# A change to a kernel

A Trainium2 kernel in raw Bass. Each change is traced through the code before it is run; then its result is given, and at the end why.

## The inputs

From the reference program:

~~~python
D_MODEL = 2048
BATCH = 1
SEQ = 512
DEPTH = 2
DEC_BATCH = 1
DEC_SEQ = 64
PAST_LEN = 512
CHUNK = 64
Q_BLOCK = 128
N_A_LAYERS = DEPTH // 2
N_B_LAYERS = DEPTH - N_A_LAYERS
FOX_HEADS = 16
FOX_HEAD_DIM = D_MODEL // FOX_HEADS
FOX_WIDTH = FOX_HEADS * FOX_HEAD_DIM
FOX_IN = 4 * FOX_WIDTH + FOX_HEADS
FOX_FORGET_BIAS = 3.0
MLA_HEADS = 16
Q_LORA_RANK = 512
KV_LORA_RANK = 512
QK_NOPE_DIM = 128
QK_ROPE_DIM = 64
V_HEAD_DIM = 128
MLA_WIDTH = MLA_HEADS * V_HEAD_DIM
MLA_IN = Q_LORA_RANK + MLA_WIDTH
MLA_SCALE = (QK_NOPE_DIM + QK_ROPE_DIM) ** -0.5
FOX_SCALE = FOX_HEAD_DIM ** -0.5
ROPE_THETA = 10000.0
NORM_EPS = 1e-6
NEG_INF = -1e30
kernel_name = 'yoco_fox_mla_streaming_encoder'
~~~

The reference program's inputs, by name, type and shape:

~~~text
x_prompt: float32 [1, 512, 2048]
x_sample: float32 [1, 64, 2048]
cache_fox_k: float32 [1, 1, 512, 16, 128]
cache_fox_v: float32 [1, 1, 512, 16, 128]
cache_fox_logf: float32 [1, 1, 512, 16]
cache_mla_ckv: float32 [1, 512, 512]
cache_mla_krope: float32 [1, 512, 64]
fox_norm_g: float32 [1, 2048]
fox_w_in: float32 [1, 2048, 8208]
fox_b_f: float32 [1, 16]
fox_q_norm_g: float32 [1, 128]
fox_k_norm_g: float32 [1, 128]
fox_w_out: float32 [1, 2048, 2048]
kv_norm_g: float32 [2048]
mla_w_dkv: float32 [2048, 576]
mla_ckv_norm_g: float32 [512]
mla_krope_norm_g: float32 [64]
mla_w_ukv: float32 [512, 16, 256]
mla_knope_norm_g: float32 [128]
mla_norm_g: float32 [1, 2048]
mla_w_in: float32 [1, 2048, 2560]
mla_qa_norm_g: float32 [1, 512]
mla_w_uq: float32 [1, 512, 16, 192]
mla_qnope_norm_g: float32 [1, 128]
mla_qrope_norm_g: float32 [1, 64]
mla_w_out: float32 [1, 2048, 2048]
~~~

## The kernel

This version passes the check below. Parts that the changes do not touch are left out, as marked.

~~~python
from contextlib import ExitStack
import numpy as np
import concourse.bass as bass
from concourse import mybir
F32 = mybir.dt.float32
F32R = mybir.dt.float32r
BF16 = mybir.dt.bfloat16
ALU = mybir.AluOpType
ACT = mybir.ActivationFunctionType
AX = mybir.AxisListType
P = 128
D_MODEL, SEQ, NEW, PAST = 2048, 512, 64, 512
# ... lines 13 to 21 left out
NT = SEQ // P
TT = NT + 1
SM = NT
KT = D_MODEL // P
LT = LAT // P
UK = 2
# ... lines 28 to 32 left out
    def __init__(self, sem, per=1, unit=1, credit=0, ahead=0):
        self.sem, self.per, self.unit, self.credit, self.ahead = sem, per, unit, credit, ahead
    def grant(self, eng):
        eng.sem_inc(self.sem, self.credit * self.unit)
    def wait(self, eng, step, k):
        v = (step * self.per + k + self.credit + self.ahead) * self.unit
        if not isinstance(v, int) or v > 0:
            eng.wait_ge(self.sem, v)
# ... lines 41 to 53 left out
class Core:
    def __init__(self, nc, ctx, dram):
# ... lines 56 to 61 left out
        self.bank = [ctx.enter_context(nc.psum_tensor(f"bank{b}", [P, 512], F32)) for b in range(8)]
        self.used = []
# ... lines 64 to 75 left out
    def sem(self, name, per=1, unit=1, credit=0, ahead=0):
        handle = self.nc.alloc_semaphore(name)
        self.used.append(handle)
# ... lines 79 to 88 left out
class Gemm:
    def __init__(self, c, tag, src, steps_, units, kk, n, raw, act, gain, place, slots=2, wplace=None):
        self.slots = slots
        self.c, self.src, self.steps, self.units, self.kk, self.n, self.raws = c, src, steps_, units, kk, n, raw
        self.hi, self.lo, self.smp = act
        self.gain = gain
        assert units % raw == 0 or raw >= units * steps_
        self.raw = [place(f"{tag}_raw{i}", [P, kk, n]) for i in range(raw)]
        place = wplace or place
        self.whi = [place(f"{tag}_whi{i}", [P, kk, n], F32R) for i in range(slots)]
        self.wlo = [place(f"{tag}_wlo{i}", [P, kk, n], F32R) for i in range(slots)]
        self.arrived = [c.sem(f"{tag}_arrived{i}", units // raw, 16) for i in range(raw)]
        self.w_hi = c.sem(f"{tag}_w_hi", units)
        self.w_lo = c.sem(f"{tag}_w_lo", units)
        self.used = c.sem(f"{tag}_used", units)
        self.done = c.sem(f"{tag}_done", NT)
    def load(self, eng, h, u):
        self.w_lo.wait(eng, h, u - self.raws + 1)
        eng.dma_start(self.raw[u % self.raws][:], self.src[h, u]).then_inc(self.arrived[u % self.raws].sem, 16)
    def make_hi(self, eng, h, u):
        self.arrived[u % self.raws].wait(eng, h, u // self.raws + 1)
        self.used.wait(eng, h, u - self.slots + 1)
        raw, hi = self.raw[u % self.raws], self.whi[u % self.slots]
        if self.gain is None:
            op = eng.activation(hi[:], raw[:], ACT.Copy)
        else:
            for k in range(self.kk):
                K = u * self.kk + k
                op = eng.activation(hi[:, k, :], raw[:, k, :], ACT.Copy, scale=self.gain[:, K:K + 1])
        op.then_inc(self.w_hi.sem, 1)
    def make_lo(self, eng, h, u):
        self.w_hi.wait(eng, h, u + 1)
        raw, hi, lo = self.raw[u % self.raws], self.whi[u % self.slots], self.wlo[u % self.slots]
        hi32 = hi[:].bitcast(F32)
        if self.gain is None:
            op = eng.tensor_tensor(lo[:], raw[:], hi32, ALU.subtract)
        else:
            for k in range(self.kk):
                K = u * self.kk + k
                op = eng.scalar_tensor_tensor(lo[:, k, :], raw[:, k, :], self.gain[:, K:K + 1], hi32[:, k, :],
                                              ALU.mult, ALU.subtract)
        op.then_inc(self.w_lo.sem, 1)
    def multiply(self, eng, h, u, t):
        out = self.c.bank[t][:, 0:self.n]
        whi, wlo = self.whi[u % self.slots], self.wlo[u % self.slots]
        first, last = u == 0, u == self.units - 1
        for k in range(self.kk):
            K = u * self.kk + k
            if t < SM:
                a_hi, a_lo = self.hi[:, K, t * P:(t + 1) * P], self.lo[:, K, t * P:(t + 1) * P]
                pairs = [(a_hi, whi), (a_hi, wlo), (a_lo, whi)]
            else:
                pairs = [(self.smp[:, K, :], whi), (self.smp[:, K, :], wlo)]
            for i, (a, w) in enumerate(pairs):
                op = eng.matmul(out, a, w[:, k, :], start=(first and k == 0 and i == 0),
                                stop=(last and k == self.kk - 1 and i == len(pairs) - 1))
        if t == SM:
            op.then_inc(self.used.sem, 1)
        elif last:
            op.then_inc(self.done.sem, 1)
def three(hi_a, lo_a, hi_b, lo_b):
    return [(hi_a, hi_b), (hi_a, lo_b), (lo_a, hi_b)]
class Transposer:
    def __init__(self, c, tag, src, act, ident, kt, banks=(0, 1, 2, 3), smp_banks=(4, 5), order=None):
        self.banks, self.smp_banks, self.order = banks, smp_banks, order
        self.c, self.src, self.ident, self.kt = c, src, ident, kt
        self.hi, self.lo, self.smp = act
# ... lines 156 to 171 left out
    def views(self, b, ks, s):
        if not s:
            k = ks[0]
            return self.c.bank[b][:, :], self.hi[:, k, :], self.lo[:, k, :]
        src = self.c.bank[b][:, 0:4 * NEW].rearrange("p (k t) -> p k t", k=4)
        return src, self.smp[:, ks[0]:ks[0] + 4, 0:NEW], self.smp[:, ks[0]:ks[0] + 4, NEW:2 * NEW]
    def pe(self, eng, part=slice(None)):
# ... lines 179 to 190 left out
    def act(self, eng, part=slice(None)):
        for i, b, ks, s, _ in self.jobs()[part]:
            src, hi, lo = self.views(b, ks, s)
            eng.wait_ge(self.turned.sem, i + 1)
            eng.activation(hi, src, ACT.Copy).then_inc(self.hi_out.sem, 1)
    def dve(self, eng, part=slice(None)):
        for i, b, ks, s, _ in self.jobs()[part]:
            src, hi, lo = self.views(b, ks, s)
            eng.wait_ge(self.hi_out.sem, i + 1)
            eng.tensor_tensor(lo, src, hi.bitcast(F32), ALU.subtract).then_inc(self.lo_out.sem, 1)
class Front:
    AHEAD = {0: (1,), 6: (2, 3), 11: (4, 5), 16: (6, 7)}
    FORGET = {0: (0,), 1: (1,), 2: (2, 3), 3: (4, 5), 4: (6, 7)}
    UNITS = KT // UK
    def __init__(self, c, K, H, free_at):
        self.c, self.K = c, K
        self.hi, self.lo, self.smp = K.act
        self.xt = [c.at(f"a_xt{u}", [P, UK, SEQ + NEW], F32, c.Y + u * 4608) for u in range(self.UNITS)]
# ... lines 209 to 213 left out
        self.sq = [place(f"a_sq{i}", [P, UK, SEQ + NEW]) for i in range(2)]
        self.acc, self.sum = place("a_acc", [P, UK, SEQ + NEW]), place("a_sum", [P, SEQ + NEW])
        self.wf, self.wfs = place("a_wf", [P, KT, HEADS]), place("a_wfs", [P, KT, 48], F32R)
        self.rb = place("a_rb", [P, TT, HEADS])
        assert place.cur[0] <= H.scratch_end
        place = c.packer(free_at)
        self.lf = place("a_lf", [HEADS, TIME])
        self.ss, self.half = place("a_ss", [P, TT]), place("a_half", [P, TT])
# ... lines 222 to 227 stand in the diff
        self.zero, self.decay_out = s("a_zero"), s("a_decay_out")
        self.f_mm, self.f_mv, self.f_sum = s("a_f_mm"), s("a_f_mv"), s("a_f_sum")
        self.ss_mm, self.ss_out, self.root, self.rows = s("a_ss_mm"), s("a_ss_out"), s("a_root"), s("a_rows")
        self.row_mm, self.scaled = s("a_row_mm"), s("a_scaled")
# ... lines 232 to 239 stand in the diff
            if u == 1:
                sp.dma_start(self.wf[:], d["w_f"]).then_inc(self.wf_in.sem, 16)
        sp.dma_start(K.ident[:], d["ident"]).then_inc(self.consts.sem, 16)
        for dst, name in K.loads:
# ... lines 244 to 253 left out
    def pool(self, pool):
        pool.memset(self.ss[:], 1.0).then_inc(self.zero.sem, 1)
        pool.memset(self.half[:], -0.5).then_inc(self.zero.sem, 1)
        pool.memset(self.wfs[:].bitcast(F32), 0.0).then_inc(self.zero.sem, 1)
        pool.wait_ge(self.added.sem, self.UNITS - 1)
        pool.wait_ge(self.zero.sem, 3)
# ... lines 260 to 265 stand in the diff
        act_.activation(self.hi[:, k, :], self.xt[u][:, :, 0:SEQ], ACT.Copy)
        act_.activation(self.smp[:, k, 0:NEW], self.xt[u][:, :, SEQ:], ACT.Copy).then_inc(self.x_hi.sem, 1)
    def act_square(self, act_, u):
        if u >= 2:
            act_.wait_ge(self.added.sem, max(u - 2, 1))
        act_.activation(self.sq[u % 2][:], self.xt[u][:], ACT.Square).then_inc(self.squared.sem, 1)
# ... lines 272 to 279 left out
        act_.activation(self.fbs[:, 0, :], b[6][0:HEADS, NEW:2 * NEW], ACT.Copy).then_inc(self.f_mv.sem, 1)
        act_.activation(self.fbs[:, 1, :], b[6][32:32 + HEADS, 0:NEW], ACT.Copy).then_inc(self.f_mv.sem, 1)
        act_.activation(self.fbs[:, 2, :], b[6][32:32 + HEADS, NEW:2 * NEW], ACT.Copy).then_inc(self.f_mv.sem, 1)
    def act_soft(self, act_):
        act_.wait_ge(self.f_sum.sem, 6)
# ... lines 285 to 290 stand in the diff
        dve.tensor_tensor(self.lo[:, k, :], self.xt[u][:, :, 0:SEQ], self.hi[:, k, :].bitcast(F32), ALU.subtract)
        dve.tensor_tensor(self.smp[:, k, NEW:2 * NEW], self.xt[u][:, :, SEQ:], self.smp[:, k, 0:NEW].bitcast(F32),
                          ALU.subtract).then_inc(self.x_lo.sem, 1)
    def dve_add(self, dve, u):
        dve.wait_ge(self.squared.sem, u + 1)
# ... lines 296 to 300 left out
        if u == self.UNITS - 1:
            dve.wait_ge(self.added.sem, u)
            dve.tensor_tensor(self.sum[:], self.acc[:, 0, :], self.acc[:, 1, :], ALU.add).then_inc(self.added.sem, 1)
    def dve_forget_weights(self, dve):
        gain = self.K.g_fox[:].rearrange("p (k o) -> p k o", o=1).broadcast_to([P, KT, HEADS])
        dve.wait_ge(self.wf_in.sem, 16)
        dve.tensor_tensor(self.wf[:], self.wf[:], gain, ALU.mult).then_inc(self.wf_g.sem, 1)
        dve.wait_ge(self.wf_hi.sem, 1)
        dve.tensor_tensor(self.wfs[:, :, 32:48], self.wf[:], self.wfs[:, :, 0:HEADS].bitcast(F32),
                          ALU.subtract).then_inc(self.wf_lo.sem, 1)
# ... lines 311 to 340 left out
    def dve_scan(self, dve):
        z, e, lf, F, one = self.z, self.e, self.lf, self.F, self.one
        dve.wait_ge(self.soft.sem, 2)
        dve.scalar_tensor_tensor(lf[:, 0:SEQ], z[:, 0:SEQ], 0.0, e[:, 0:SEQ], ALU.min, ALU.subtract).then_inc(self.logs.sem, 1)
        dve.scalar_tensor_tensor(lf[:, SEQ + PAST:], z[:, SEQ:], 0.0, e[:, SEQ:], ALU.min, ALU.subtract).then_inc(self.logs.sem, 1)
        dve.wait_ge(self.logs.sem, 2)
        dve.wait_ge(self.zero.sem, 4)
        dve.tensor_tensor_scan(F[:, 0:SEQ], one[:, 0:SEQ], lf[:, 0:SEQ], 0.0, ALU.mult, ALU.add).then_inc(self.scan.sem, 1)
# ... lines 349 to 354 stand in the diff
        pe.wait_ge(self.wf_lo.sem, 1)
        for k in range(u * UK, (u + 1) * UK):
            for i, a in enumerate((self.hi, self.lo)):
                op = pe.matmul(b[5][0:48, :], self.wfs[:, k, :], a[:, k, :], start=(k == 0 and i == 0),
                               stop=(k == KT - 1 and i == 1))
        if u == self.UNITS - 1:
            op.then_inc(self.f_mm.sem, 1)
        for k in range(u * UK, (u + 1) * UK):
            op = pe.matmul(b[6][0:48, 0:2 * NEW], self.wfs[:, k, :], self.smp[:, k, :], start=(k == 0), stop=(k == KT - 1))
        if u == self.UNITS - 1:
# ... lines 365 to 371 stand in the diff
                           start=True, stop=True)
        op.then_inc(self.ss_mm.sem, 1)
    def pe_rows(self, pe):
        I = self.K.ident
        pe.wait_ge(self.rows.sem, 1)
# ... lines 377 to 382 left out
class Consts:
    def __init__(self, c):
# ... lines 385 to 392 left out
        self.one_col = place("one_col", [P, 1])
# ... lines 394 to 401 left out
        self.act = (c.at("x_hi", [P, KT, SEQ], F32R, c.X), c.at("x_lo", [P, KT, SEQ], F32R, c.X + 32768),
                    c.at("x_smp", [P, KT, 2 * NEW], F32R, c.X + 65536))
class FoxHead:
# ... lines 405 to 409 left out
    def __init__(self, c, K, place):
        self.c, self.K = c, K
        self.jobs = {n: (s, i) for i, (n, s) in enumerate(zip(self.NAMES, self.SLOTS))}
        self.slots = {False: dict(zip(self.NAMES, self.SLOTS)), True: dict(zip(self.NAMES, self.LAST))}
        self.raw = place("b_raw", [P, TT, 4, HD])
# ... lines 415 to 429 left out
        self.pt = [(place(f"b_pt{j}hi", [P, SEQ - f], F32R), place(f"b_pt{j}lo", [P, SEQ - f], F32R))
# ... lines 431 to 433 left out
        self.on = place("b_on", [NEW, HD])
# ... lines 435 to 485 left out
    def split_views(self, name):
# ... lines 487 to 498 left out
        if name[0] == "p":
            j = int(name[1])
            hi, lo = self.pt[j]
            a = j * P - self.first[j]
            return [(b[:, j * P:], hi[:, a:], lo[:, a:])]
        raise KeyError(name)
    def act_split(self, eng, g, name):
# ... lines 506 to 510 left out
        for src, hi, lo in self.split_views(name):
            op = eng.activation(hi, src, ACT.Copy)
        op.then_inc(self.hi_done.sem, 1)
    def dve_split(self, eng, g, name):
        self.hi_done.wait(eng, g, self.SPLITS.index(name) + 1)
        if name == "cache_k":
            eng.tensor_tensor(self.nklo[:, 0:PAST], self.ck[:], self.nkhi[:, 0:PAST].bitcast(F32),
                              ALU.subtract).then_inc(self.ck_lo.sem, 1)
            return
        for src, hi, lo in self.split_views(name):
            op = eng.tensor_tensor(lo, src, hi.bitcast(F32), ALU.subtract)
        self.release(op, name)
    def act_take(self, eng, h, t, gemm):
        if t < SM:
            gemm.done.wait(eng, h, t + 1)
            eng.activation(self.raw[:, t, :, :], self.c.bank[t][:, :].rearrange("p (s d) -> p s d", s=4),
                           ACT.Copy, scale=self.K.rstd0[:, t:t + 1]).then_inc(self.took.sem, 1)
        else:
            gemm.used.wait(eng, h, gemm.units)
# ... lines 530 to 534 left out
        raw = self.raw[0:NEW, SM, :, :].rearrange("p s d -> p (s d)")
# ... lines 536 to 538 left out
    def act_squares(self, eng, g):
        self.took_smp.wait(eng, g, 1)
        self.took.wait(eng, g, NT)
        for n, t in ((P, slice(0, NT)), (NEW, slice(SM, TT))):
            op = eng.activation(self.qk2[0:n, t, :, :], self.raw[0:n, t, 0:2, :], ACT.Square)
        op.then_inc(self.sq.sem, 1)
    def act_values(self, eng, g):
        for n, t in ((P, slice(0, NT)), (NEW, slice(SM, TT))):
# ... lines 547 to 550 left out
    def act_tanh(self, eng, g):
        for n, t in ((P, slice(0, NT)), (NEW, slice(SM, TT))):
            op = eng.activation(self.gate[0:n, t, :], self.raw[0:n, t, 3, :], ACT.Tanh, scale=0.5)
        op.then_inc(self.tanh.sem, 1)
    def act_exp(self, eng, g, name):
        b = self.bank(name)
        if name in ("sa", "sb"):
            i = ("sa", "sb").index(name)
            self.negmax.wait(eng, g, TT)
            op = eng.activation(self.pn[:, i * 288:(i + 1) * 288], b[0:NEW, 0:288], ACT.Exp, bias=self.nm[0:NEW, SM:TT],
                                scale=-1.0, accum_out=self.r2[:, i:i + 1])
        else:
            i = int(name[1])
            self.negmax.wait(eng, g, NT - i)
            op = eng.activation(self.p[i][:], b[:, 0:(i + 1) * P], ACT.Exp, bias=self.nm[:, i:i + 1],
                                scale=-1.0, accum_out=self.rs[:, i:i + 1])
# ... lines 567 to 577 left out
        src = self.bank("on")[NEW:2 * NEW, 0:256].rearrange("p (a d) -> p a d", a=2)
# ... lines 579 to 582 left out
    def dve_sums(self, eng, g):
        self.sq.wait(eng, g, 1)
        for n, t in ((P, slice(0, NT)), (NEW, slice(SM, TT))):
# ... lines 586 to 590 left out
    def dve_norm(self, eng, g):
        self.rst.wait(eng, g, 1)
        for t in range(TT):
            for s, gain in ((0, self.K.gq), (1, self.K.gk)):
                x = self.raw[0:rows(t), t, s, :]
                op = eng.scalar_tensor_tensor(x, x, self.rstd[0:rows(t), 2 * t + s:2 * t + s + 1], gain[0:rows(t), :],
                                              ALU.mult, ALU.mult)
        op.then_inc(self.normed.sem, 1)
    def dve_values(self, eng, g):
        self.v_hi.wait(eng, g, 1)
        for n, t in ((P, slice(0, NT)), (NEW, slice(SM, TT))):
            op = eng.tensor_tensor(self.v[0:n, t, 1, :], self.raw[0:n, t, 2, :], self.v[0:n, t, 0, :].bitcast(F32),
                                   ALU.subtract)
# ... lines 604 to 611 left out
    def dve_max(self, eng, g, name):
# ... lines 613 to 618 left out
        if name in ("sa", "sb"):
            i = ("sa", "sb").index(name)
            x, lo = b[0:NEW, 0:288], self.sn_lo[:, i * 288:(i + 1) * 288]
            self.sn_moved.wait(eng, g, i + 1)
            eng.tensor_tensor(lo, lo, self.decay_new[:, i * 288:(i + 1) * 288], ALU.add).then_inc(self.sn_added.sem, 1)
# ... lines 624 to 652 left out
        src = self.bank("on")[0:NEW, 0:256].rearrange("p (a d) -> p a d", a=2)
        self.release(eng.tensor_tensor(self.on_sum[:], src, self.on_lo[:], ALU.add), "on")
# ... lines 655 to 658 left out
    def pe_job(self, eng, g, name):
        K, b = self.K, self.bank(name)
# ... lines 661 to 665 left out
        elif name in ("q", "k"):
            for t in range(NT):
                op = eng.transpose(b[:, t * P:(t + 1) * P], self.raw[:, t, "qk".index(name), :], K.ident[:, :])
        elif name in ("s0", "s1", "s2", "s3"):
# ... lines 670 to 673 left out
            q = slice(i * P, (i + 1) * P)
            for m, (x, y) in enumerate(three(self.qhi, self.qlo, self.khi, self.klo)):
                op = eng.matmul(b[:, 0:n], x[:, q], y[:, 0:n], start=(m == 0), stop=(m == 2))
        elif name in ("sa", "sb"):
            i = ("sa", "sb").index(name)
            k = slice(i * 288, (i + 1) * 288)
# ... lines 680 to 693 left out
        elif name == "o":
# ... lines 695 to 697 left out
            for j in range(NT):
                f = self.first[j]
                for m, (x, y) in enumerate(three(self.v[:, j, 0, :], self.v[:, j, 1, :], *self.pt[j])):
# ... lines 701 to 716 left out
def block_b(c, K, proj):
# ... lines 718 to 720 left out
    G = Gemm(c, "b", d["w_fox"], HEADS, KT // UK, UK, 512, RAW_FOX, act, K.g_fox, place)
    H = FoxHead(c, K, place)
    A = Front(c, K, H, place.cur[0])
# ... lines 724 to 727 left out
    with nc.Block() as block:
        @block.sync
        def _(sp):
            def body(h, last, g):
# ... lines 732 to 745 left out
                if h is not None:
# ... lines 747 to 753 left out
                    else:
                        A.sp_end(sp)
# ... lines 756 to 760 left out
                    if g is None:
                        A.sp_logf(sp)
            A.sp_start(sp, G)
# ... lines 764 to 767 left out
            for u in range(proj.G.raws):
                G.w_lo.wait(sp, HEADS - 1, U - proj.G.raws + u + 1)
# ... lines 770 to 776 left out
            sp.wait_ge(A.out.sem, 32)
        @block.gpsimd
        def _(pool):
# ... lines 780 to 784 left out
            A.pool(pool)
            pool.wait_ge(A.consts.sem, A.n_const)
# ... lines 787 to 803 left out
        def _(act_):
            def body(h, last, g):
                for s in range(5 * U):
                    if g is None:
                        for u in A.AHEAD.get(s, ()):
                            A.act_x(act_, u)
                    if h is not None and (s == 0 or (s > 5 and s % 5 == 1)) and not (last and s // 5 == U - 1):
                        n = s // 5 + 1
                        G.make_hi(act_, h + n // U if n >= U else h, n % U)
                    if g is None:
                        if s == 0:
                            A.act_square(act_, 0)
                        for u in A.AHEAD.get(s, ()):
                            A.act_square(act_, u)
                        if s == 0:
                            A.act_forget_weights(act_)
                        if s == 26:
                            A.act_logits(act_)
                            A.act_soft(act_)
                        if s == 31:
                            act_.activation(H.warm[:], K.one_col[:], ACT.Tanh)
                    if h is not None and last and s == 5 * (U - 1):
                        G.used.wait(act_, h, U - 1)
# ... lines 827 to 829 left out
                    if h is None and s == 5 * (U - 2) + 1:
                        proj.G.make_hi(act_, 0, U - 1)
                    if g is not None:
# ... lines 833 to 841 left out
                        for name, slot in H.slots[h is None].items():
                            if slot + 1 == s:
# ... lines 844 to 862 left out
                                if name == "ont" and h is None:
                                    H.wait_out_of(act_, g, name)
                                    proj.split_new_hi(act_, U - 1)
                                    proj.G.make_hi(act_, 1, 0)
                    if h is not None and s >= 5 * (U - 1) + 1:
                        t = s - 5 * (U - 1) - 1
                        if t == 0 and g is None:
                            act_.wait_ge(A.root.sem, 1)
                        if t == 0 and g is not None:
                            H.v_lo.wait(act_, g, 1)
                            H.gated.wait(act_, g, 1)
                            H.out.wait(act_, g, 4)
# ... lines 875 to 883 stand in the diff
                body(h, False, h - 1)
            body(HEADS - 1, True, HEADS - 2)
            H.wait_out_of(act_, HEADS - 2, "ont")
            body(None, True, HEADS - 1)
        @block.vector
# ... lines 889 to 895 stand in the diff
                        for u in A.AHEAD.get(s, ()):
                            A.dve_x(dve, u)
                        if s == 26:
                            A.dve_mean_squares(dve)
                    if h is not None and (s == 0 or (s > 5 and s % 5 == 1)) and not (last and s // 5 == U - 1):
                        n = s // 5 + 1
                        G.make_lo(dve, h + n // U if n >= U else h, n % U)
                    if g is None:
                        for u in A.AHEAD.get(s, ()):
                            A.dve_add(dve, u)
                        if s == 0:
                            A.dve_forget_weights(dve)
                        if s == 26:
                            A.dve_rows(dve)
                            A.dve_logits(dve)
                            A.dve_soft(dve)
                        if s == 31:
                            A.dve_scan(dve)
# ... lines 914 to 917 left out
                    if h is None and s == 5 * (U - 2) + 1:
                        proj.G.make_lo(dve, 0, U - 1)
                    if g is not None:
# ... lines 921 to 931 left out
                        for name, slot in H.slots[h is None].items():
                            if slot + 1 == s:
# ... lines 934 to 945 left out
                                elif name == "ont" and h is None:
                                    proj.split_new_lo(dve, U - 1)
                                    proj.G.make_lo(dve, 1, 0)
                        if s == H.slots[h is None]["sb"] + 3:
# ... lines 950 to 958 stand in the diff
                body(h, False, h - 1)
            body(HEADS - 1, True, HEADS - 2)
            body(None, True, HEADS - 1)
        @block.tensor
        def _(pe):
            def body(h, last, g):
# ... lines 965 to 980 stand in the diff
                            if u == 4:
                                A.pe_sums(pe)
                        if g is None and (u, t) == (5, 2):
                            A.pe_rows(pe)
                    else:
# ... lines 986 to 990 left out
                        proj.multiply(pe, u, t)
# ... lines 992 to 1001 left out
class OutProj:
    def __init__(self, c, K, tag, w, o, act, resid, base, finish, raw, lead, gplace=None, fplace=None):
# ... lines 1004 to 1006 left out
        self.G = Gemm(c, tag, w, D_MODEL // 512, KT // UK, UK, 512, raw, act, None, gplace or place)
# ... lines 1008 to 1017 left out
    def split_hi(self, act_, u):
        hi, _, smp = self.act
        k = slice(u * UK, (u + 1) * UK)
        act_.activation(hi[:, k, :], self.o[:, k, 0:SEQ], ACT.Copy)
        act_.activation(smp[:, k, 0:NEW], self.o[:, k, SEQ:SEQ + NEW], ACT.Copy).then_inc(self.hi_o.sem, 1)
        self.G.make_hi(act_, 0, u)
    def split_rows_hi(self, act_, u):
        k = slice(u * UK, (u + 1) * UK)
        act_.activation(self.act[0][:, k, :], self.o[:, k, 0:SEQ], ACT.Copy).then_inc(self.hi_o.sem, 1)
    def split_new_hi(self, act_, u):
        k = slice(u * UK, (u + 1) * UK)
        act_.activation(self.act[2][:, k, 0:NEW], self.o[:, k, SEQ:SEQ + NEW], ACT.Copy).then_inc(self.hi_o.sem, 1)
    def split_rows_lo(self, dve, u):
        hi, lo, _ = self.act
        k = slice(u * UK, (u + 1) * UK)
        dve.wait_ge(self.hi_o.sem, u + 1)
        dve.tensor_tensor(lo[:, k, :], self.o[:, k, 0:SEQ], hi[:, k, :].bitcast(F32), ALU.subtract).then_inc(self.lo_o.sem, 1)
    def split_new_lo(self, dve, u):
        smp = self.act[2]
        k = slice(u * UK, (u + 1) * UK)
        dve.wait_ge(self.hi_o.sem, u + 2)
        dve.tensor_tensor(smp[:, k, NEW:2 * NEW], self.o[:, k, SEQ:SEQ + NEW], smp[:, k, 0:NEW].bitcast(F32),
                          ALU.subtract).then_inc(self.lo_o.sem, 1)
    def split_o_lo(self, eng, u):
        hi, lo, smp = self.act
        k = slice(u * UK, (u + 1) * UK)
        eng.wait_ge(self.hi_o.sem, u + 1)
        eng.tensor_tensor(lo[:, k, :], self.o[:, k, 0:SEQ], hi[:, k, :].bitcast(F32), ALU.subtract)
        eng.tensor_tensor(smp[:, k, NEW:2 * NEW], self.o[:, k, SEQ:SEQ + NEW], smp[:, k, 0:NEW].bitcast(F32),
                          ALU.subtract).then_inc(self.lo_o.sem, 1)
    def split_lo(self, dve, u):
        hi, lo, smp = self.act
        k = slice(u * UK, (u + 1) * UK)
        dve.wait_ge(self.hi_o.sem, u + 1)
        dve.tensor_tensor(lo[:, k, :], self.o[:, k, 0:SEQ], hi[:, k, :].bitcast(F32), ALU.subtract)
        dve.tensor_tensor(smp[:, k, NEW:2 * NEW], self.o[:, k, SEQ:SEQ + NEW], smp[:, k, 0:NEW].bitcast(F32),
                          ALU.subtract).then_inc(self.lo_o.sem, 1)
        self.G.make_lo(dve, 0, u)
    def multiply(self, pe, u, t):
        if t == 0:
            self.G.w_lo.wait(pe, 0, u + 1)
            pe.wait_ge(self.lo_o.sem, u + 1)
        if t == SM and self.lead and u == self.G.units - 1:
            pe.wait_ge(self.lo_o.sem, u + 2)
        self.G.multiply(pe, 0, u, t)
# ... lines 1063 to 1065 left out
    def load_res(self, sp, n):
        if n >= 2:
            self.rows_out.wait(sp, n - 2, TT)
        for q, t in ((P, slice(0, NT)), (NEW, slice(SM, TT))):
            sp.dma_start(self.res[n % 2][0:q, t, :],
                         self.resid[0:q, t, n * 512:(n + 1) * 512]).then_inc(self.res_in[n % 2].sem, 16)
    def block(self):
        c, G, F, res, tmp = self.c, self.G, self.finish, self.res, self.tmp
# ... lines 1074 to 1076 left out
        with c.nc.Block() as block:
# ... lines 1078 to 1105 left out
            def _(act_):
                for n in range(N):
                    for u in left[n]:
                        if n == 0:
                            self.split_hi(act_, u)
                        elif u:
                            G.make_hi(act_, n, u)
# ... lines 1113 to 1116 left out
                    if n + 1 < N:
                        if left[n]:
                            G.make_hi(act_, n + 1, 0)
                    elif self.ahead:
                        self.ahead.make_hi(act_, 0, 0)
                    G.used.wait(act_, n, U)
# ... lines 1123 to 1127 left out
            def _(dve):
                for n in range(N):
                    for u in left[n]:
                        if n == 0:
                            self.split_lo(dve, u)
                        elif u:
                            G.make_lo(dve, n, u)
                        if n == N - 1 and u:
                            F.dve_unit(dve, u - 1)
                    if n + 1 < N:
                        if left[n]:
                            G.make_lo(dve, n + 1, 0)
                    elif self.ahead:
                        self.ahead.make_lo(dve, 0, 0)
# ... lines 1142 to 1154 left out
            def _(pe):
                for n in range(N):
                    for u in left[n]:
                        for t in self.tiles(n, u):
                            if n == 0:
                                self.multiply(pe, u, t)
                                continue
                            if t == self.tiles(n, u)[0]:
                                G.w_lo.wait(pe, n, u + 1)
                            if u == 0:
                                rows_out.wait(pe, n - 1, t + 1)
                            G.multiply(pe, n, u, t)
# ... lines 1167 to 1169 left out
class FinishC:
    def __init__(self, c, K, tag, place, rows_out):
        self.c, self.K, self.rows_out = c, K, rows_out
# ... lines 1173 to 1182 left out
    def sp_step(self, sp, n):
        self.rows_out.wait(sp, n, TT)
        for q, t in ((P, slice(0, NT)), (NEW, slice(SM, TT))):
# ... lines 1186 to 1193 left out
        K = self.K
# ... lines 1195 to 1238 left out
    def pe_tail(self, pe, ahead):
        for u in range(self.EARLY):
            ahead.w_lo.wait(pe, 0, u + 1)
# ... lines 1242 to 1306 left out
def block_de(c, K, S, fin, Gd, Gf):
# ... lines 1308 to 1320 left out
    raw = place("d_raw", [P, TT, LAT + ROPE])
# ... lines 1322 to 1329 left out
    M = 2 * TT
# ... lines 1331 to 1414 left out
    with nc.Block() as block:
        @block.sync
        def _(sp):
# ... lines 1418 to 1424 left out
            for G, n in seq:
                for u in left(G, n):
# ... lines 1427 to 1447 left out
                    if (G, n, u) == (Ge, 6, 0):
                        Gm.w_lo.wait(sp, 4, U)
# ... lines 1450 to 1457 left out
        def _(pool):
# ... lines 1459 to 1481 left out
            for i, (t, a) in enumerate(((S.cos, 0), (S.sin, H2), (S.cos, H2), (S.sin, 0))):
                gain = S.gqr[:, a:a + H2].rearrange("p (o d) -> p o d", o=1).broadcast_to([P, M, H2])
                pool.tensor_tensor(flat(tab[:, i, :, :, :]), flat(t[:]), gain, ALU.mult).then_inc(e_init.sem, 1)
# ... lines 1485 to 1490 left out
        def _(act_):
            def take(G, n):
                if G is Ge:
# ... lines 1494 to 1502 left out
                    G.used.wait(act_, n, G.units)
                    act_.activation(x[0:NEW, :, SM, :], c.bank[SM][NEW:2 * NEW, 0:2 * BR].rearrange("p (h d) -> p h d", h=2),
                                    ACT.Copy).then_inc(e_took_lo.sem, 1)
                elif G is Gd or n == 0:
# ... lines 1507 to 1511 left out
                    for t in range(NT):
                        G.done.wait(act_, n, t + 1)
                        act_.activation(raw[:, t, a:a + w], c.bank[t][:, 0:w], ACT.Copy,
                                        scale=K.rstd1[:, t:t + 1]).then_inc(took.sem, 1)
                    G.used.wait(act_, n, U)
                    act_.activation(raw[0:NEW, SM, a:a + w], c.bank[SM][NEW:2 * NEW, 0:w], ACT.Copy).then_inc(took_lo.sem, 1)
                else:
# ... lines 1519 to 1521 left out
                    for t in range(NT):
                        G.done.wait(act_, n, t + 1)
                        act_.activation(gate[:, t, :], c.bank[t][:, :], ACT.Tanh,
                                        scale=K.half_rstd1[:, t:t + 1]).then_inc(th.sem, 1)
                    G.used.wait(act_, n, U)
# ... lines 1527 to 1530 left out
                    act_.activation(gate[0:NEW, SM, :], lat_lo[:], ACT.Tanh,
                                    scale=K.half_rstd1[0:NEW, SM:TT]).then_inc(th.sem, 1)
            for j, (G, n) in enumerate(seq):
                for u in left(G, n):
# ... lines 1535 to 1559 left out
                    if (G, n, u) == (Ge, 7, 3):
                        act_.wait_ge(pc_in.sem, 16)
                        Gm.used.wait(act_, 4, U)
# ... lines 1563 to 1569 left out
        def _(dve):
# ... lines 1571 to 1596 left out
            for j, (G, n) in enumerate(seq):
                for u in left(G, n):
# ... lines 1599 to 1623 left out
                    if (G, n, u) == (Gm, 0, 4):
                        dve.wait_ge(init.sem, 3)
                        dve.wait_ge(past_hi.sem, 1)
                        dve.tensor_tensor(S.kr[1][0:ROPE, SEQ:SEQ + PAST], pkr[:], S.kr[0][0:ROPE, SEQ:SEQ + PAST].bitcast(F32),
                                          ALU.subtract).then_inc(past_lo.sem, 1)
                    if (G, n) == (Gm, 0) and u in halves:
                        Tc.dve(dve, halves[u])
                    if G is Gm and (n, u) in kr_at:
                        i, cols, src = kr_at[n, u]
                        dve.wait_ge(kr_hi.sem, i)
                        dve.tensor_tensor(S.kr[1][0:ROPE, cols], src, S.kr[0][0:ROPE, cols].bitcast(F32),
                                          ALU.subtract).then_inc(kr_lo.sem, 1)
# ... lines 1636 to 1643 left out
                    if (G, n, u) == (Ge, 7, 3):
                        dve.wait_ge(past_hi.sem, 2)
                        dve.tensor_tensor(S.pc[1][:], pc[:], S.pc[0][:].bitcast(F32), ALU.subtract).then_inc(past_lo.sem, 1)
# ... lines 1647 to 1654 left out
        def _(pe):
            for j, (G, n) in enumerate(seq):
                last, m = seq[j - 1] if j else (None, 0)
                for u in left(G, n):
                    G.w_lo.wait(pe, n, u + 1)
# ... lines 1660 to 1696 left out
class MlaHead:
# ... lines 1698 to 1708 left out
        self.c, self.K, self.S = c, K, S
        self.G = G
# ... lines 1711 to 1720 left out
        self.on = place("f_on", [NEW, HD])
# ... lines 1722 to 1794 left out
    def split_views(self, name):
# ... lines 1796 to 1799 left out
        if name in full:
            hi, lo = full[name]
# ... lines 1802 to 1813 left out
        hi, lo = self.pt[j]
        a = j * P - self.first[j]
        return [(b[:, j * P:], hi[:, a:], lo[:, a:])]
    def pe_tile(self, eng, h, tau, par):
        S, G = self.S, self.G
        whi, wlo = G.whi[par], G.wlo[par]
        bank = self.c.bank[tau // 2]
        if tau == 0:
            G.w_lo.wait(eng, h, 1)
# ... lines 1823 to 1825 left out
        for k in range(LT):
            if tau < 2 * NT:
                hi, lo = (S.c[0], S.c[1]) if tau < NT else S.pc
# ... lines 1829 to 1839 left out
        K, S, b, v = self.K, self.S, self.bank(name), self.v_own[par]
# ... lines 1841 to 1845 left out
        I = K.ident
# ... lines 1847 to 1856 left out
        elif name in ("kp", "ka"):
# ... lines 1858 to 1860 left out
        elif name in ("s0", "s1", "s2", "s3"):
# ... lines 1862 to 1868 left out
        elif name in ("sa", "sb"):
# ... lines 1870 to 1913 left out
        elif name in self.SPLITS:
# ... lines 1915 to 1930 left out
    def act_exp(self, eng, g, name):
        b = self.bank(name)
        if name in ("sa", "sb"):
            i = ("sa", "sb").index(name)
            self.negmax.wait(eng, g, TT)
            op = eng.activation(self.pn[:, i * 288:(i + 1) * 288], b[0:NEW, 0:288], ACT.Exp, bias=self.nm[0:NEW, SM:TT],
                                scale=-1.0, accum_out=self.r2[:, i:i + 1])
# ... lines 1938 to 1956 left out
    def act_weights(self, eng, h, par):
        G = self.G
        G.arrived[0].wait(eng, h, 1)
        if not isinstance(h, int) or h > 1:
            G.done.wait(eng, h - 2, NT)
        eng.activation(G.whi[par][:], G.raw[0][:], ACT.Copy).then_inc(G.w_hi.sem, 1)
    def dve_weights(self, eng, h, par):
        G = self.G
        G.w_hi.wait(eng, h, 1)
        eng.tensor_tensor(G.wlo[par][:], G.raw[0][:], G.whi[par][:].bitcast(F32), ALU.subtract).then_inc(G.w_lo.sem, 1)
# ... lines 1967 to 1970 left out
        src = self.c.bank[b][:, :].rearrange("p (t n) -> p t n", t=2)[:, :, HD:]
        return src, v[:, t:t + 2, 0, :], v[:, t:t + 2, 1, :]
    def act_values(self, eng, h, b, par):
        src, hi, _ = self.value_views(b, par)
# ... lines 1975 to 1983 left out
        elif name in ("sa", "sb"):
# ... lines 1985 to 2039 left out
    def dve_values(self, eng, h, b, par):
        self.v_hi.wait(eng, h, b + 1)
        src, hi, lo = self.value_views(b, par)
        eng.tensor_tensor(lo, src, hi.bitcast(F32), ALU.subtract).then_inc(self.v_lo.sem, 1)
def block_f(c, K, S, G, tail):
# ... lines 2045 to 2058 left out
    with nc.Block() as block:
        @block.sync
        def _(sp):
# ... lines 2062 to 2083 left out
            G.w_lo.wait(sp, HEADS - 1, 1)
# ... lines 2085 to 2259 left out
def program(nc, dram):
    with ExitStack() as ctx:
        c = Core(nc, ctx, dram)
        K = Consts(c)
        proj = OutProj(c, K, "c", dram["w_out1"], K.o_fox, K.act, dram["x"], c.W, FinishC, raw=RAW_FOX, lead=KT // UK)
        c.used = []
        block_b(c, K, proj)
        c.old = c.used
        S = Shared(c)
# ... lines 2269 to 2273 left out
        Gf.used = Gf.done
# ... lines 2275 to 2280 left out
def lay_out(a):
# ... lines 2282 to 2300 left out
    xt = np.concatenate([g["x_prompt"][0], g["x_sample"][0]]).T
# ... lines 2302 to 2357 left out
~~~

## The check

Each version is built for the chip and then run in the instruction-level simulator with its race detector on. The run must end, and the outputs must be finite and agree with the reference within bounds. A version can fail by a data race, a semaphore race, a deadlock, NaN or inf, wrong values, a read of memory that it has not written, or a refusal by the build. The simulator fills memory that was never written with NaN and refuses most reads of bytes that still belong to an earlier tile. The race detector takes semaphore waits and drains, with what follows from them, as order. Queue order serves between TensorE's matmuls and transposes, except in the row-tile case below; on another engine it does not order a compute instruction's write after an earlier compute instruction's read, whatever the distance. It also counts as data races, when nothing orders them, two engines on one PSUM bank and 32-partition quadrant, reads included; two matmuls from different row tiles of one tiling mode into one bank and quadrant; and two Pool instructions in which different Q7 cores both read or both write the same 16 partitions, the cores being counted from each operand's start partition. A wait on an engine's compute instruction covers its earlier compute instructions. Most reads of SBUF or PSUM bytes last written under another tensor's name are refused, padding included.

## Change 1, to the kernel above

~~~diff
--- before.py
+++ after.py
@@ -222,6 +222,8 @@
         assert place.cur[0] <= K.base, (place.cur[0], K.base)
         s = c.sem
         self.gain_in, self.consts = s("a_gain_in"), s("a_consts")
+        self.first_x, self.first_w, self.first_hi, self.first_lo = (s(f"a_first_{n}") for n in ("x", "w", "hi", "lo"))
+        self.ones = s("a_ones")
         self.x_in = [s(f"a_x_in{u}") for u in range(self.UNITS)]
         self.x_hi, self.x_lo, self.squared, self.added = s("a_x_hi"), s("a_x_lo"), s("a_squared"), s("a_added")
         self.wf_in, self.wf_g, self.wf_hi, self.wf_lo = s("a_wf_in"), s("a_wf_g"), s("a_wf_hi"), s("a_wf_lo")
@@ -232,8 +234,12 @@
         self.soft, self.logs, self.scan, self.f_neg, self.out = (s(f"a_{n}") for n in ("soft", "logs", "scan", "f_neg", "out"))
     def sp_start(self, sp, G):
         K, d = self.K, self.c.dram
+        sp.dma_start(self.xt[0][:, 0, :], d["xt"][0][:, 0, :]).then_inc(self.first_x.sem, 16)
+        sp.dma_start(G.raw[0][:, 0, :], G.src[0, 0][:, 0, :]).then_inc(self.first_w.sem, 16)
         sp.dma_start(K.g_fox[:], d["g_fox"]).then_inc(self.gain_in.sem, 16)
-        for u in range(self.UNITS):
+        sp.dma_start(self.xt[0][:, 1, :], d["xt"][0][:, 1, :]).then_inc(self.x_in[0].sem, 16)
+        sp.dma_start(G.raw[0][:, 1, :], G.src[0, 0][:, 1, :]).then_inc(G.arrived[0].sem, 16)
+        for u in range(1, self.UNITS):
             sp.dma_start(self.xt[u][:], d["xt"][u]).then_inc(self.x_in[u].sem, 16)
             if u < G.raws:
                 G.load(sp, 0, u)
@@ -260,6 +266,17 @@
         pool.memset(self.one[:], 1.0).then_inc(self.zero.sem, 1)
         pool.wait_ge(self.ss_out.sem, 2)
         pool.tensor_tensor(self.K.rstd0[:], self.ss[:], self.half[:], ALU.pow).then_inc(self.root.sem, 1)
+    def act_first(self, act_, G):
+        act_.wait_ge(self.first_x.sem, 16)
+        act_.activation(self.hi[:, 0, :], self.xt[0][:, 0, 0:SEQ], ACT.Copy).then_inc(self.first_hi.sem, 1)
+        act_.wait_ge(self.first_w.sem, 16)
+        act_.wait_ge(self.gain_in.sem, 16)
+        act_.activation(G.whi[0][:, 0, :], G.raw[0][:, 0, :], ACT.Copy, scale=G.gain[:, 0:1]).then_inc(self.first_hi.sem, 1)
+        act_.wait_ge(self.x_in[0].sem, 16)
+        act_.activation(self.hi[:, 1, :], self.xt[0][:, 1, 0:SEQ], ACT.Copy)
+        act_.activation(self.smp[:, 0:UK, 0:NEW], self.xt[0][:, :, SEQ:], ACT.Copy).then_inc(self.x_hi.sem, 1)
+        G.arrived[0].wait(act_, 0, 1)
+        act_.activation(G.whi[0][:, 1, :], G.raw[0][:, 1, :], ACT.Copy, scale=G.gain[:, 1:2]).then_inc(G.w_hi.sem, 1)
     def act_x(self, act_, u):
         k = slice(u * UK, (u + 1) * UK)
         act_.wait_ge(self.x_in[u].sem, 16)
@@ -285,6 +302,20 @@
         act_.activation(self.e[:], self.e[:], ACT.Exp).then_inc(self.soft.sem, 1)
         act_.wait_ge(self.soft.sem, 1)
         act_.activation(self.e[:], self.e[:], ACT.Ln, bias=self.K.one_col[0:HEADS, :]).then_inc(self.soft.sem, 1)
+    def dve_first(self, dve, G):
+        x, hi32, whi32 = self.xt[0], self.hi[:].bitcast(F32), G.whi[0][:].bitcast(F32)
+        dve.wait_ge(self.first_hi.sem, 1)
+        dve.tensor_tensor(self.lo[:, 0, :], x[:, 0, 0:SEQ], hi32[:, 0, :], ALU.subtract)
+        dve.wait_ge(self.first_hi.sem, 2)
+        dve.scalar_tensor_tensor(G.wlo[0][:, 0, :], G.raw[0][:, 0, :], G.gain[:, 0:1], whi32[:, 0, :], ALU.mult,
+                                 ALU.subtract).then_inc(self.first_lo.sem, 1)
+        dve.wait_ge(self.x_hi.sem, 1)
+        dve.tensor_tensor(self.lo[:, 1, :], x[:, 1, 0:SEQ], hi32[:, 1, :], ALU.subtract)
+        dve.tensor_tensor(self.smp[:, 0:UK, NEW:2 * NEW], x[:, :, SEQ:], self.smp[:, 0:UK, 0:NEW].bitcast(F32),
+                          ALU.subtract).then_inc(self.x_lo.sem, 1)
+        G.w_hi.wait(dve, 0, 1)
+        dve.scalar_tensor_tensor(G.wlo[0][:, 1, :], G.raw[0][:, 1, :], G.gain[:, 1:2], whi32[:, 1, :], ALU.mult,
+                                 ALU.subtract).then_inc(G.w_lo.sem, 1)
     def dve_x(self, dve, u):
         k = slice(u * UK, (u + 1) * UK)
         dve.wait_ge(self.x_hi.sem, u + 1)
@@ -349,6 +380,25 @@
         dve.tensor_tensor_scan(F[:, SEQ:], one[:, SEQ:], lf[:, SEQ:], 0.0, ALU.mult, ALU.add).then_inc(self.scan.sem, 1)
         dve.wait_ge(self.scan.sem, 2)
         dve.tensor_scalar(self.nF[:], F[:], -1.0, None, ALU.mult).then_inc(self.f_neg.sem, 1)
+    def pe_first(self, pe, G):
+        b, whi, wlo = self.c.bank, G.whi[0], G.wlo[0]
+        tile = lambda t: slice(t * P, (t + 1) * P)
+        pe.wait_ge(self.first_hi.sem, 2)
+        for t in range(NT):
+            pe.matmul(b[t][:, :], self.hi[:, 0, tile(t)], whi[:, 0, :], start=True, stop=False)
+        pe.wait_ge(self.first_lo.sem, 1)
+        for t in range(NT):
+            pe.matmul(b[t][:, :], self.hi[:, 0, tile(t)], wlo[:, 0, :], start=False, stop=False)
+            pe.matmul(b[t][:, :], self.lo[:, 0, tile(t)], whi[:, 0, :], start=False, stop=False)
+        pe.wait_ge(self.x_lo.sem, 1)
+        G.w_lo.wait(pe, 0, 1)
+        for t in range(NT):
+            for x, w in three(self.hi[:, 1, tile(t)], self.lo[:, 1, tile(t)], whi[:, 1, :], wlo[:, 1, :]):
+                pe.matmul(b[t][:, :], x, w, start=False, stop=False)
+        for k in range(UK):
+            pe.matmul(b[SM][:, :], self.smp[:, k, :], whi[:, k, :], start=(k == 0), stop=False)
+            op = pe.matmul(b[SM][:, :], self.smp[:, k, :], wlo[:, k, :], start=False, stop=False)
+        op.then_inc(G.used.sem, 1)
     def pe_forget(self, pe, u):
         b = self.c.bank
         pe.wait_ge(self.x_lo.sem, u + 1)
@@ -365,7 +415,7 @@
             op.then_inc(self.f_mm.sem, 1)
     def pe_sums(self, pe):
         pe.wait_ge(self.added.sem, self.UNITS)
-        pe.wait_ge(self.gain_in.sem, 17)
+        pe.wait_ge(self.ones.sem, 1)
         for t in range(TT):
             n = rows(t)
             op = pe.matmul(self.c.bank[7][0:n, t:t + 1], self.sum[:, t * P:t * P + n], self.K.one_col[:, :],
@@ -875,9 +925,7 @@
                         H.act_take(act_, h, t, G)
                 if h is not None:
                     H.act_take(act_, h, SM, G)
-            A.act_x(act_, 0)
-            act_.wait_ge(A.gain_in.sem, 16)
-            G.make_hi(act_, 0, 0)
+            A.act_first(act_, G)
             body(0, False, None)
             act_.wait_ge(zero.sem, 8)
             with act_.Fori(1, HEADS - 1) as h:
@@ -889,7 +937,7 @@
         def _(dve):
             for bank_free in H.free:
                 bank_free.grant(dve)
-            dve.memset(K.one_col[:], 1.0).then_inc(A.gain_in.sem, 1)
+            dve.memset(K.one_col[:], 1.0).then_inc(A.ones.sem, 1)
             def body(h, last, g):
                 for s in range(5 * U):
                     if g is None:
@@ -950,9 +998,8 @@
                             H.dve_scale_gate(dve, g)
                 if h is not None:
                     H.dve_take(dve, h)
-            A.dve_x(dve, 0)
-            dve.wait_ge(A.gain_in.sem, 17)
-            G.make_lo(dve, 0, 0)
+            dve.wait_ge(A.gain_in.sem, 16)
+            A.dve_first(dve, G)
             body(0, False, None)
             dve.wait_ge(zero.sem, 8)
             with dve.Fori(1, HEADS - 1) as h:
@@ -965,16 +1012,19 @@
                 for s in range(5 * U):
                     u, t = s // 5, s % 5
                     if h is not None:
-                        if t == 0:
+                        if t == 0 and (g is not None or u):
                             G.w_lo.wait(pe, h, u + 1)
                         if u == 0 and g is not None:
                             if t < SM:
                                 H.took.wait(pe, g, t + 1)
                             else:
                                 H.took_smp.wait(pe, g, 1)
-                        if g is None and t == 0:
+                        if g is None and t == 0 and u:
                             pe.wait_ge(A.x_lo.sem, u + 1)
-                        G.multiply(pe, h, u, t)
+                        if g is not None or u:
+                            G.multiply(pe, h, u, t)
+                        elif t == 0:
+                            A.pe_first(pe, G)
                         if g is None and t == SM:
                             for v in A.FORGET.get(u, ()):
                                 A.pe_forget(pe, v)
~~~

### Trace

1. Hunks in order.
- `Front.__init__`: five semaphores, `first_x/w/hi/lo` and `ones`.
- `sp_start`: unit 0 of `xt` and of `G.raw` arrives as halves k=0 and k=1. The loop starts at u=1.
- `act_first`: writes `hi[:,0:2]`, `smp[:,0:2,0:64]`, `whi[0]`. Increments `first_hi` (2), `x_hi` (1), `w_hi` (1).
- `dve_first`: writes `lo[:,0:2]`, the upper half of `smp`, and `wlo[0]`. Increments `first_lo`, `x_lo`, `w_lo`.
- `pe_first`: banks 0 to 4, head 0, unit 0. Increments `used`.
- `pe_sums` waits on `ones`; the memset of `one_col` increments `ones`.
- - ACT and DVE prologues call the new functions; the PE body calls `pe_first` and skips `multiply` for g None, u=0.

2. DMA halves. `self.xt[0][:, 0, :]` is [128, 576], and its source `d["xt"][0][:, 0, :]` has the same shape. `G.raw[0][:, 0, :]` is [128, 512] from `G.src[0, 0][:, 0, :]`. The two halves cover both k values, so no byte of unit 0 stays unloaded. The old `load(0,0)` waited for `(0*8 + 1 - raws)`, at most zero, so dropping it loses no wait. `if u == 1` for `w_f` still fires.

3. Could a count shift? `x_in[0]` gets 16 from half 1 only, and ACT waits for 16. `first_x` gets 16 from half 0, also waited by ACT. `arrived[0]` gets 16 from half 1; `G.arrived[0].wait(act_, 0, 1)` asks for 16. When unit u=raws reuses slot 0, `make_hi` asks for (1+1)*16 = 32, which is 16 from the half plus 16 from the next load. Had both halves incremented `arrived[0]`, this would have broken; half 0 uses `first_w`. No two DMAs in flight share one of these semaphores: the next load into slot 0 waits `w_lo` ≥ 1, which follows `w_hi`, which follows ACT's wait on `arrived[0]`.

4. ACT. After `first_x` ≥ 16 it reads `xt[0][:,0]`; after `first_w` and `gain_in` ≥ 16 it reads `raw[0][:,0]` and the gain; after `x_in[0]` it reads half 1 and both halves of columns 512 to 575, half 0 being already covered by `first_x`. Then `arrived[0]` before `raw[0][:,1]`. Gains are columns 0 and 1, matching K = u*kk+k for u=0. Totals are `x_hi` 1 and `w_hi` 1, as from `act_x(0)` and `make_hi(0,0)`. `act_square(0)` later reads all of `xt[0]` with both waits behind it on ACT.

5. DVE. `gain_in` ≥ 16 precedes `dve_first`. `first_hi` ≥ 1 means `hi[:,0]` is written and, through ACT's wait, that `xt[0][:,0]` has landed. `first_hi` ≥ 2 gives `whi[0][:,0]` and `raw[0][:,0]`. `x_hi` ≥ 1 covers `hi[:,1]`, the ACT instruction before it, and `smp`. `w_hi` ≥ 1 covers `whi[0][:,1]`. No DVE instruction here reads what another DVE instruction wrote, so the Trainium skill's warning in "VectorE: DVE Perf Modes" about unfenced same-engine reads does not apply. All SBUF inputs start at partition 0, so the quadrant hang is also absent. Operands have the same types as in `make_lo`, and `hi32[:, 0, :]` indexes a bitcast view as `make_lo` does.

6. PE, first phase. `first_hi` ≥ 2 covers `hi[:,0]` (increment 1) and `whi[0][:,0]` (increment 2). For t=0..3, `start=True` lands once in each of banks 0, 1, 2, 3. Could an open group in one bank be cleared by another's start? The skill page "PSUM — Partial Sum Buffer" puts the cleared zone at one bank times the quadrants written, so four open groups in four banks do not touch each other.

7. PE, second phase. `first_lo` ≥ 1 comes from the `wlo[0][:,0]` instruction and covers the earlier `lo[:,0]` write on DVE. Products are hi·wlo and lo·whi with `start=False`. Third phase: `x_lo` ≥ 1 gives `lo[:,1]`, `smp`, and through `x_hi` `hi[:,1]`; `w_lo` ≥ 1 gives `wlo[0][:,1]` and through `w_hi` `whi[0][:,1]`. `three(...)` with hi_b = whi and lo_b = wlo yields (hi,whi), (hi,wlo), (lo,whi). Each bank gets six products, the set of the old `multiply`; order differs only in bank interleaving and even the per-bank order is kept.

8. Bank 4: k=0 whi start=True, k=0 wlo, k=1 whi, k=1 wlo, all others start False. `smp[:, k, :]` has 128 columns, filling 128 partitions. The last increments `used` once, as t==SM did. `done` is incremented only at u=7, so nothing is missing.

9. PE body for head 0: s=0 calls `pe_first`; s=1..4 issue no multiply, and s=4 runs `pe_forget(0)`, whose `x_lo` ≥ 1 is met, on banks 5 and 6. At s=5, u=1: waits `w_lo` ≥ 2, `x_lo` ≥ 2, then `multiply(u=1)` with `first` false, adding to banks written. Middle heads have g not None, so `g is not None or u` keeps every wait and multiply, including u=0. In the last body h is None and the branch is not entered.

10. Slot reuse. Unit 2 rewrites `whi[0]`: `used.wait` gives 0+2-2+1 = 1, from `pe_first`'s last matmul, which covers earlier PE reads; the DVE reads of `whi[0]` precede through PE's `w_lo` wait. Rewriting `wlo[0]` follows `w_hi` ≥ 3, hence the same `used`. The load into `raw[0]` after `w_lo` ≥ 1 follows both engines' reads of both halves.

11. Does any printed reader of `one_col` lose its order when 17 disappears? `pe_sums` waits `ones` ≥ 1. On ACT, `act_soft` and `warm` read it much later; `act_square` for u ≥ 2 already waited on `added`, incremented by DVE after its memset, which covers that memset. No remaining printed line asks `gain_in` for 17. The DVE's forget-weight multiply reads `g_fox` after its own 16 wait. Splitting also leaves `gain_in` with a single source.

12. Deadlock? ACT's first steps wait only on DMAs; DVE waits ACT and `gain_in`; PE waits both; SP's u≥1 loads wait at most on `w_lo`, fed by transfers issued before the loop. No cycle. Five more semaphores: the total stands in left-out lines, so it cannot be summed. There is no SBUF growth.

13. Weighing. No fault is found. The riskiest access is PE reading `lo[:,0]`, which has no increment of its own; `pe.wait_ge(self.first_lo.sem, 1)` closes it through the later DVE instruction. The remaining doubt is the semaphore total and left-out users of `gain_in`. The forecast is that this version should pass.

Verdict before the run: it passes the check (chance of passing: 92 in 100).

### Result

The version passed the check. It also gave the right result on a Trainium2 chip.

## Why change 1 passed

A near version failed with a semaphore race:

~~~text
SemaphoreRace: Activation (I-465) waits for semaphore $162 a_gain_in >= 16, which can be met by DVE (I-949) (incremented it to 1), SP (I-164) (incremented it to 17) and also by SP (I-164) (incremented it to 17): on hardware the wait may pass after either.
~~~

From that version to this one:

~~~diff
--- before.py
+++ after.py
@@ -224,4 +224,5 @@
         self.gain_in, self.consts = s("a_gain_in"), s("a_consts")
         self.first_x, self.first_w, self.first_hi, self.first_lo = (s(f"a_first_{n}") for n in ("x", "w", "hi", "lo"))
+        self.ones = s("a_ones")
         self.x_in = [s(f"a_x_in{u}") for u in range(self.UNITS)]
         self.x_hi, self.x_lo, self.squared, self.added = s("a_x_hi"), s("a_x_lo"), s("a_squared"), s("a_added")
@@ -415,5 +416,5 @@
     def pe_sums(self, pe):
         pe.wait_ge(self.added.sem, self.UNITS)
-        pe.wait_ge(self.gain_in.sem, 17)
+        pe.wait_ge(self.ones.sem, 1)
         for t in range(TT):
             n = rows(t)
@@ -937,5 +938,5 @@
             for bank_free in H.free:
                 bank_free.grant(dve)
-            dve.memset(K.one_col[:], 1.0).then_inc(A.gain_in.sem, 1)
+            dve.memset(K.one_col[:], 1.0).then_inc(A.ones.sem, 1)
             def body(h, last, g):
                 for s in range(5 * U):
@@ -998,5 +999,5 @@
                 if h is not None:
                     H.dve_take(dve, h)
-            dve.wait_ge(A.gain_in.sem, 17)
+            dve.wait_ge(A.gain_in.sem, 16)
             A.dve_first(dve, G)
             body(0, False, None)
~~~

The weak place is the wait in `act_first` on `gain_in` >= 16. It guards the `g_fox` DMA, whose gain scales `whi[0]`. In the near version `dve.memset(K.one_col[:], 1.0)` also incremented `a_gain_in`, which therefore ended at 17. The message names DVE I-949 (to 1) and SP I-164 (to 17) as able to meet Activation I-465's wait for 16.

The Trainium skill's page "DMA: Bandwidth & Descriptors" says that a DMA's 16 is a count of increments that arrive separately, and that only the full 16 means all data has landed. The memset's 1 plus 15 of the DMA's would pass the wait early. Here the memset increments `A.ones`, `pe_sums` waits `self.ones.sem` >= 1, and DVE waits `gain_in` >= 16. The value 16 can then come from the DMA alone.

The shared count and an ACT wait for 16 stand in the earlier passing kernel too. No printed wait orders the memset against that wait. Likely the difference is that there `g_fox` was issued first and ACT waited on the later, larger `x_in[0]` transfer before it. The change issues `g_fox` behind two half transfers and has ACT wait for it sooner.

The trace in hindsight. The forecast was right. Step 11 decides it: "Splitting also leaves `gain_in` with a single source" is the true protection. It is said in passing, without noting that the memset's 1 could replace one of the DMA's 16 under ACT's wait. Step 3 applies the same rule properly to `arrived[0]`. Step 13 ranks the read of `lo[:,0]` as riskiest, whereas the near version failed at `gain_in`. Steps 12 and 13 leave the semaphore total and unseen users of `gain_in` open, resting on left-out lines; the pass settles both, and the chip run gave the right result.

To carry over. When a change moves a DMA later or its wait earlier, check that a wait for 16 on its semaphore cannot be met partly by another engine's increment. Give the other event its own semaphore if it can.
